# A change to a kernel

A Trainium2 kernel in Tile. Each change is traced through the code before it is run; then its result is given, and at the end why.

## The inputs

From the reference program:

~~~python
D_MODEL = 2048
BATCH = 1
SEQ = 512
DEPTH = 1
HEAD_DIM = 64
ATT_WIDTH = 1024
RWKV_WIDTH = 1024
MIX_WIDTH = ATT_WIDTH + RWKV_WIDTH
N_ATT_HEADS = ATT_WIDTH // HEAD_DIM
N_RWKV_HEADS = RWKV_WIDTH // HEAD_DIM
DIL_PATTERNS = ((128, 1), (512, 4), (2048, 16))
ATT_BLOCK = 128
ROPE_THETA = 10000.0
DECAY_LORA = 64
AAA_LORA = 64
GATE_LORA = 160
NORM_EPS = 1e-5
LNX_EPS = 64e-5
SHIFT_WIDTH = 3 * RWKV_WIDTH + DECAY_LORA + AAA_LORA + GATE_LORA
IN_WIDTH = 4 * ATT_WIDTH + SHIFT_WIDTH + RWKV_WIDTH
kernel_name = 'hymba_rwkv7_dilated_attention_hybrid'
_first_inputs = setup_inputs
_narrow_inputs = setup_inputs
~~~

The reference program's inputs, by name, type and shape:

~~~text
x: float32 [1, 512, 2048]
norm_g: float32 [1, 2048]
w_in: float32 [1, 2048, 8480]
shift_mu: float32 [1, 3360]
w0: float32 [1, 1024]
w2: float32 [1, 64, 1024]
a0: float32 [1, 1024]
a2: float32 [1, 64, 1024]
g2: float32 [1, 160, 1024]
k_k: float32 [1, 1024]
k_a: float32 [1, 1024]
r_k: float32 [1, 16, 64]
lnx_g: float32 [1, 1024]
lnx_b: float32 [1, 1024]
w_out: float32 [1, 2048, 2048]
final_g: float32 [2048]
~~~

## The kernel

This version passes the check below.

~~~python
import math
from contextlib import ExitStack
import numpy as np
import concourse.bass as bass
import concourse.tile as tile
from concourse import mybir
from concourse.masks import make_identity
from concourse._compat import with_exitstack
F32 = mybir.dt.float32
F32R = mybir.dt.float32r
I32 = mybir.dt.int32
AF = mybir.ActivationFunctionType
ALU = mybir.AluOpType
AX = mybir.AxisListType
PSUM = bass.MemoryType.PSUM
DRAM = bass.MemoryType.DRAM
P = 128
T = 512
D = 2048
KT = D // P
NP = 8
C = 64
NCH = T // C
KAPPA = math.exp(-0.5)
EPS = 1e-5
LNX_EPS = 64e-5
VB = 352
PV = {}
_o = 0
for _n, _c in (("mu", 25), ("mu_gl", 2), ("w0", 8), ("a0", 8), ("k_k", 8), ("k_a", 8),
               ("r_k", 8), ("lnx_g", 8), ("lnx_b", 8), ("norm_g", 16)):
    PV[_n] = _o
    _o += _c
NPV = _o
@with_exitstack
def hymba_kernel(ctx: ExitStack, tc: tile.TileContext, xT, x, wa, wb, wo, pv, w2a2, g2, fg,
                 cst, rope, amask, bmask, out):
    nc = tc.nc
    ctx.enter_context(tc.manual_schedule())
    V, S, G, TE = nc.vector, nc.scalar, nc.gpsimd, nc.tensor
    hp = ctx.enter_context(tc.tile_pool(name="hp", bufs=1))
    cp = ctx.enter_context(tc.tile_pool(name="cp", bufs=1))
    wp = ctx.enter_context(tc.tile_pool(name="wp", bufs=3))
    kp = ctx.enter_context(tc.tile_pool(name="kp", bufs=1))
    sp = ctx.enter_context(tc.tile_pool(name="sp", bufs=4))
    pm = ctx.enter_context(tc.tile_pool(name="pm", bufs=4, space=PSUM))
    pp = ctx.enter_context(tc.tile_pool(name="pp", bufs=4, space=PSUM))
    dp = ctx.enter_context(tc.tile_pool(name="dp", bufs=1, space=DRAM))
    K2N, K4N, RAWN, AHEAD = 22, 7, 2, 2
    def k2(shape, name, dt=F32):
        return kp.tile(shape, dt, tag="k2", bufs=K2N, name=name)
    def k4(shape, name, dt=F32):
        return kp.tile(shape, dt, tag="k4", bufs=K4N, name=name)
    def ps(name, shape=(P, 512)):
        return pp.tile(list(shape), F32, tag="ps", name=name)
    def small(shape, name, bufs=12, dt=F32):
        return sp.tile(shape, dt, tag=f"s{shape[1]}", bufs=bufs, name=name)
    pvt = cp.tile([P, NPV], F32, name="pvt")
    nc.scalar.dma_start(pvt, pv)
    def col(n, i):
        return pvt[:, PV[n] + i:PV[n] + i + 1]
    csts = cp.tile([P, 386], F32, name="csts")
    nc.scalar.dma_start(csts, cst)
    ident = csts[:, 0:128]
    maskmq = csts[:, 128:256]
    bones = csts[:, 256:384]
    hb2 = csts[:, 384:386]
    bmt = cp.tile([P, T], F32, name="bmt")
    nc.scalar.dma_start(bmt, bmask)
    dm = cp.tile([P, 256], F32, name="dm")
    nc.scalar.dma_start(dm, amask[:, 1280:1536])
    ones = cp.tile([P, P], F32, name="ones")
    V.memset(ones, 1.0)
    hw0 = cp.tile([P, 16], F32, name="hw0")
    V.tensor_scalar(hw0, pvt[:, PV["w0"]:PV["w0"] + 16], 0.5, None, ALU.mult)
    hth, htl = [], []
    rstd = cp.tile([P, T], F32, name="rstd")
    rtok = cp.tile([P, 4], F32, name="rtok")
    kt_b, xt_b = [], []
    def prologue():
        acc = k2([P, T], "acc")
        feed.load()
        for k in range(KT):
            xk = k2([P, T], f"xk{k}")
            nc.sync.dma_start(xk, xT[k])
            if k == 7:
                feed.load()
            hh = hp.tile([P, T], F32R, tag=f"hh{k}", name=f"hh{k}")
            hl = hp.tile([P, T], F32R, tag=f"hl{k}", name=f"hl{k}")
            S.activation(hh, xk, AF.Copy, scale=col("norm_g", k))
            V.scalar_tensor_tensor(hl, xk, col("norm_g", k), hh.bitcast(F32), ALU.mult, ALU.subtract)
            if k == 0:
                G.tensor_tensor(acc, xk, xk, ALU.mult)
                feed.split(0)
                feed.split(1)
            else:
                sq = k2([P, T], f"xsq{k}")
                S.activation(sq, xk, AF.Square)
                G.tensor_tensor(acc, acc, sq, ALU.add)
            if k == 7:
                feed.split(0)
                feed.split(1)
                feed.load()
                feed.load()
            hth.append(hh)
            htl.append(hl)
        start(rms(acc), 8.0)
        for i in range(2):
            kts = []
            for h in range(2):
                kt = cp.tile([P, NCH, C], F32, name=f"kt{i}{h}")
                G.tensor_copy(kt[H[h]], ident[H[h], H[h]][:, None, :].to_broadcast([64, NCH, C]))
                kts.append(kt)
            kt_b.append(kts)
            xt = cp.tile([P, NCH, C], F32, name=f"xtf{i}")
            G.memset(xt, 0.0)
            xt_b.append(xt)
    def rms(acc):
        pr = ps("pr")
        TE.matmul(pr, ones, acc, start=True, stop=True)
        V.tensor_scalar(rstd, pr, 1.0 / D, EPS, ALU.mult, ALU.add)
        prt = ps("prt")
        for t in range(4):
            TE.matmul(prt[:, t:t + 1], acc[:, t * P:(t + 1) * P], ones[:, 0:1], start=True, stop=True)
        V.tensor_scalar(rtok, prt[:, 0:4], 1.0 / D, EPS, ALU.mult, ALU.add)
        S.activation(rstd, rstd, AF.Sqrt)
        S.activation(rtok, rtok, AF.Sqrt)
        V.reciprocal(rstd, rstd)
        V.reciprocal(rtok, rtok)
        yield 0.9, 0.0
    chunks = []
    class Feeder:
        def __init__(self):
            self.loaded = self.split_done = self.taken = 0
            self.raw, self.hl = {}, {}
        def load(self):
            i = self.loaded
            if i >= len(chunks):
                return
            self.loaded += 1
            src, shape, name = chunks[i]
            n = shape[1] * shape[2]
            raw = wp.tile([P, 1024], F32, tag="raw", bufs=RAWN, name=f"raw{i}_{name}")
            nc.sync.dma_start(raw[:, :n].rearrange("p (a b) -> p a b", b=shape[2]), src)
            self.raw[i] = raw
        def split(self, part, nparts=2):
            i = self.split_done
            if i >= len(chunks) or i not in self.raw:
                return
            src, shape, name = chunks[i]
            n = shape[1] * shape[2]
            if part == 0:
                self.hl[i] = (wp.tile([P, 1024], F32R, tag="whi", name=f"whi{i}"),
                              wp.tile([P, 1024], F32R, tag="wlo", name=f"wlo{i}"))
            hi, lo = self.hl[i]
            sl = slice(part * n // nparts, (part + 1) * n // nparts)
            raw = self.raw[i]
            S.activation(hi[:, sl], raw[:, sl], AF.Copy)
            V.tensor_tensor(lo[:, sl], raw[:, sl], hi[:, sl].bitcast(F32), ALU.subtract)
            if part == nparts - 1:
                self.split_done += 1
                del self.raw[i]
        def get(self):
            i = self.taken
            self.taken += 1
            src, shape, name = chunks[i]
            n = shape[1] * shape[2]
            hi, lo = self.hl.pop(i)
            return (hi[:, :n].rearrange("p (a b) -> p a b", b=shape[2]),
                    lo[:, :n].rearrange("p (a b) -> p a b", b=shape[2]))
        def tick(self, j):
            if self.split_done < self.taken + AHEAD:
                if j in (1, 3):
                    self.split(j // 2)
            if j == 4 and self.loaded < self.split_done + RAWN:
                self.load()
    feed = Feeder()
    sides = []
    deferred = []
    def spend(us):
        for s_ in sides:
            s_[1] -= us
    def pump(us):
        spend(us)
        for s_ in list(sides):
            while s_[1] <= 0:
                try:
                    cost, wait = next(s_[0])
                except StopIteration:
                    sides.remove(s_)
                    break
                s_[1] = 0
                spend(cost)
                s_[1] = wait
    def start(gen, wait=0.0):
        sides.append([gen, wait])
    def after(n, fn):
        deferred.append([n, fn])
    def step(us):
        for d_ in list(deferred):
            d_[0] -= 1
            if d_[0] <= 0:
                deferred.remove(d_)
                d_[1]()
        pump(us)
    items = []
    def add_a(nt, name, fn):
        for kc in range(2):
            chunks.append((wa[nt, :, kc * 8:kc * 8 + 8, :], (P, 8, P), name))
        items.append(("a", name, fn))
    def add_v(b, fn):
        for kc in range(8):
            chunks.append((wb[b, :, kc * 2:kc * 2 + 2, :], (P, 2, VB), f"v{b}"))
        items.append(("v", b, fn))
    def add_o(nb, fn):
        for kc in range(8):
            chunks.append((wo[nb, :, kc * 2:kc * 2 + 2, :], (P, 2, 512), f"o{nb}"))
        items.append(("o", nb, fn))
    def add_call(fn):
        items.append(("c", None, fn))
    def run_main():
        for kind, name, fn in items:
            if kind == "c":
                fn()
            elif kind == "a":
                acc_ps = pm.tile([P, T], F32, tag="mm", name=f"mm_{name}")
                for kc in range(2):
                    hi, lo = feed.get()
                    for kk in range(8):
                        k = kc * 8 + kk
                        TE.matmul(acc_ps, hi[:, kk, :], hth[k], start=(k == 0), stop=False)
                        step(0.216)
                        TE.matmul(acc_ps, hi[:, kk, :], htl[k], start=False, stop=False)
                        step(0.216)
                        TE.matmul(acc_ps, lo[:, kk, :], hth[k], start=False, stop=(k == KT - 1))
                        feed.tick(kk)
                        step(0.216)
                after(2, lambda f=fn, a=acc_ps: f(a))
            else:
                n = VB if kind == "v" else 512
                pool, tag = (pp, "ps") if kind == "o" and name % 2 else (pm, "mm")
                acc_ps = [pool.tile([P, 512], F32, tag=tag, name=f"m{kind}{name}{t}") for t in range(4)]
                hs_, ls_ = (hth, htl) if kind == "v" else (mh, ml)
                for kc in range(8):
                    hi, lo = feed.get()
                    for kk in range(2):
                        k = kc * 2 + kk
                        for t in range(4):
                            o = acc_ps[t][:, 0:n]
                            tsl = slice(t * P, (t + 1) * P)
                            us = 0.216 * n / 512
                            TE.matmul(o, hs_[k][:, tsl], hi[:, kk, :], start=(k == 0), stop=False)
                            step(us)
                            TE.matmul(o, hs_[k][:, tsl], lo[:, kk, :], start=False, stop=False)
                            step(us)
                            TE.matmul(o, ls_[k][:, tsl], hi[:, kk, :], start=False, stop=(k == KT - 1))
                            feed.tick(kk * 4 + t)
                            step(us)
                after(2, lambda f=fn, a=acc_ps: f(a))
    def drain():
        while sides or deferred:
            step(1.0)
    def shift_evac(src, mu, name, rows=P, scaled=True):
        u = k2([P, T + 1], f"u_{name}")
        G.memset(u[:rows, 0:1], 0.0)
        if scaled:
            V.tensor_tensor(u[:rows, 1:T + 1], src, rstd[:rows], ALU.mult)
        else:
            S.copy(u[:rows, 1:T + 1], src)
        d = k2([P, T], f"d_{name}")
        G.tensor_tensor(d[:rows], u[:rows, 0:T], u[:rows, 1:T + 1], ALU.subtract)
        V.scalar_tensor_tensor(d[:rows], d[:rows], mu, u[:rows, 1:T + 1], ALU.mult, ALU.add)
        return d
    def flip_t(o, i, idn, row):
        if row == 0:
            TE.transpose(o, i, idn)
        else:
            TE.matmul(o, i, idn, start=True, stop=True)
    spill = {}
    def spill_out(key, t):
        d = dp.tile([P, T], F32, name=f"sp_{key}")
        nc.sync.dma_start(d, t)
        spill[key] = d
    H = [slice(0, 64), slice(64, 128)]
    state = {}
    scanned = set()
    def c3(t):
        return t.rearrange("p (c t) -> p c t", t=C)
    def pre(p, r, k, v):
        kt, xt = kt_b[p % 2], xt_b[p % 2]
        pc = slice(p * P, (p + 1) * P)
        wsl = cp.tile([P, P], F32, tag="w2a2s", bufs=2, name=f"w2a2_{p}")
        nc.sync.dma_start(wsl, w2a2[:, pc])
        kk = k2([P, T], f"kk{p}")
        S.activation(kk, k, AF.Copy, scale=col("k_k", p))
        sq = k2([P, T], f"sq{p}")
        S.activation(sq, kk, AF.Square)
        yield 0.0, 2.0
        pw = ps(f"pw{p}")
        TE.matmul(pw, wsl[0:64], tl[0:64], start=True, stop=True)
        sw = k2([P, T], f"sw{p}")
        S.activation(sw, pw, AF.Tanh, bias=hw0[:, p:p + 1], scale=0.5)
        V.tensor_scalar(sw, sw, 0.5, 0.5, ALU.mult, ALU.add)
        yield 0.86, 0.6
        pa = ps(f"pa{p}")
        TE.matmul(pa, wsl[64:128], tl[64:128], start=True, stop=True)
        a = k2([P, T], f"a{p}")
        S.activation(a, pa, AF.Tanh, bias=hw0[:, 8 + p:9 + p], scale=0.5)
        cum = k2([P, T], f"cum{p}")
        V.tensor_tensor_scan(cum, bmt, sw, 0.0, ALU.mult, ALU.add)
        V.tensor_scalar(a, a, 0.5, 0.5, ALU.mult, ALU.add)
        yield 0.86, 0.6
        pss = ps(f"pss{p}")
        TE.matmul(pss[0:2], hb2, sq, start=True, stop=True)
        W = k2([P, NCH, C + 1], f"W{p}")
        G.memset(W[:, :, 0:1], 1.0)
        S.activation(W[:, :, 1:C + 1], c3(cum), AF.Exp, scale=-KAPPA)
        wi = k2([P, NCH, C], f"wi{p}")
        S.activation(wi, c3(cum), AF.Exp, scale=KAPPA)
        sss = k2([2, T], f"sss{p}")
        S.copy(sss, pss[0:2])
        yield 0.86, 0.6
        ssd = dp.tile([2, T], F32, name=f"ssd{p}")
        nc.sync.dma_start(ssd, sss)
        ssb = sp.tile([P, 32], F32, tag="ssb", bufs=2, name=f"ssb{p}")
        for g in range(4):
            nc.sync.dma_start(ssb[32 * g:32 * g + 32, :], ssd.rearrange("h (b t) -> (h b) t", t=32))
        bt = k2([P, T], f"bt{p}")
        V.tensor_tensor(bt, kk, a, ALU.mult)
        while p >= 2 and p - 2 not in scanned:
            yield 0.0, 0.6
        wc = small([P, NCH], f"wc{p}")
        V.tensor_copy(wc[:, :, None], W[:, :, C:C + 1])
        F = [k4([P, NCH, P], f"F{h}_{p}") for h in range(2)]
        for h in range(2):
            G.tensor_tensor(F[h][H[h], :, C:P], c3(r)[H[h]], W[H[h], :, 1:C + 1], ALU.mult)
        for h in range(2):
            V.scalar_tensor_tensor(F[h][H[h], :, 0:C], c3(kk)[H[h]], -1.0, W[H[h], :, 0:C], ALU.mult, ALU.mult)
        V.tensor_tensor(c3(bt), c3(bt), wi, ALU.mult)
        yield 0.0, 1.3
        V.tensor_scalar(a, a, -1.0, col("k_a", p), ALU.add, ALU.mult)
        V.scalar_tensor_tensor(k, a, 1.0, k, ALU.add, ALU.mult)
        ktl = k2([P, T], f"ktl{p}")
        V.tensor_tensor(c3(ktl), c3(k), wi, ALU.mult)
        V.scalar_tensor_tensor(r, r, col("r_k", p), k, ALU.mult, ALU.mult)
        yield 0.0, 2.5
        mq = k4([P, NCH, P], f"mq{p}")
        mb = maskmq[:, None, :].to_broadcast([P, 4, P])
        for q in range(2):
            g1 = ps(f"g1_{p}{q}", (P, 4, P))
            for c4 in range(4):
                c = 4 * q + c4
                for h in range(2):
                    TE.matmul(g1[H[h], c4, :], bt[H[h], c * C:(c + 1) * C], F[h][H[h], c, :], start=True, stop=True)
            V.tensor_tensor(mq[:, 4 * q:4 * q + 4, :], g1, mb, ALU.mult)
            yield 1.0, 0.65
        md = dp.tile([2, NCH, 2, 32, 32], F32, name=f"md{p}")
        for h in range(2):
            for b in range(2):
                r0 = 64 * h + 32 * b
                nc.sync.dma_start(md[h, :, b].rearrange("c s t -> s c t"), mq[r0:r0 + 32, :, 32 * b:32 * b + 32])
        Mp = k4([P, 32, 32], f"Mp{p}")
        for g in range(4):
            nc.sync.dma_start(Mp[32 * g:32 * g + 32], md.rearrange("h c b s t -> (h c b) s t"))
        start(subst(p, Mp, ssb, xt), 6.0)
        for q in range(2):
            g2_ = ps(f"g2_{p}{q}", (P, 4, P))
            for c4 in range(4):
                c = 4 * q + c4
                for h in range(2):
                    TE.matmul(g2_[H[1 - h], c4, :], ktl[H[h], c * C:(c + 1) * C], F[h][H[h], c, :], start=True, stop=True)
            for h in range(2):
                V.tensor_tensor(F[h][H[1 - h], 4 * q:4 * q + 4, :], g2_[H[1 - h]], mb[H[1 - h]], ALU.mult)
            yield 1.0, 0.65
        A = [k2([P, NCH, C], f"A{h}_{p}") for h in range(2)]
        btok = k2([P, NCH, C], f"btok{p}")
        def tok(src, flip, name):
            t_ps = ps(name, (P, NCH, C))
            for c in range(NCH):
                for h in range(2):
                    ho = H[1 - h] if flip else H[h]
                    flip_t(t_ps[ho, c, :], src[H[h], c * C:(c + 1) * C], ident[H[h], H[h]], ho.start)
            return t_ps
        t_ps = tok(bt, False, f"tb{p}")
        S.copy(btok, t_ps)
        yield 0.8, 0.65
        t_ps = tok(ktl, True, f"tk{p}")
        for h in range(2):
            S.copy(kt[h][H[1 - h]], t_ps[H[1 - h]])
        yield 0.8, 0.65
        t_ps = tok(v, True, f"tv{p}")
        for h in range(2):
            S.copy(A[h][H[1 - h]], t_ps[H[1 - h]])
            G.memset(A[h][H[h], 0, :], 0.0)
        yield 0.8, 0.65
        pb = ps(f"pb{p}")
        TE.matmul(pb, bones, r, start=True, stop=True)
        bn = k2([P, T], f"bn{p}")
        V.tensor_tensor(bn, pb, v, ALU.mult)
        state[p] = dict(F=F, mq=mq, A=A, btok=btok, kt=kt, xt=xt, wc=wc, bn=bn)
        yield 0.86, 0.0
    def subst(p, Mp, ssb, xt):
        rn2 = sp.tile([P, 32], F32, tag="rn2", bufs=2, name=f"rn2_{p}")
        V.tensor_scalar(rn2, ssb, 1e-24, None, ALU.max)
        V.reciprocal(rn2, rn2)
        V.tensor_tensor(Mp, Mp, rn2[:, None, :].to_broadcast([P, 32, 32]), ALU.mult)
        XT = sp.tile([P, 8, 32], F32, tag="XT", bufs=2, name=f"XT{p}")
        tmp = sp.tile([P, 8, 32], F32, tag="Xtmp", bufs=2, name=f"Xtmp{p}")
        V.tensor_tensor(XT, dm.rearrange("p (c t) -> p c t", t=32), rn2[:, None, :].to_broadcast([P, 8, 32]), ALU.mult)
        yield 0.0, 1.5
        for j in range(31):
            n = 31 - j
            V.tensor_tensor(tmp[:, :, j + 1:32], XT[:, :, j:j + 1].to_broadcast([P, 8, n]),
                            Mp[:, j, j + 1:32][:, None, :].to_broadcast([P, 8, n]), ALU.mult)
            V.tensor_tensor(XT[:, :, j + 1:32], XT[:, :, j + 1:32], tmp[:, :, j + 1:32], ALU.add)
            if j % 2:
                yield 0.0, 0.6
        xd = dp.tile([2, NCH, 2, 32, 32], F32, name=f"xd{p}")
        xdf = xd.rearrange("h c b s t -> (h c b) s t")
        for g in range(4):
            nc.sync.dma_start(xdf[:, 8 * g:8 * g + 8, :], XT[32 * g:32 * g + 32])
        for h in range(2):
            for b in range(2):
                r0 = 64 * h + 32 * b
                nc.sync.dma_start(xt[r0:r0 + 32, :, 32 * b:32 * b + 32], xd[h, :, b].rearrange("c s t -> s c t"))
        yield 0.0, 7.0
        start(scan(p))
    HOP = 0.64
    def scan(p):
        st = state.pop(p)
        F, mq, A, btok, kt, xt, wc = (st[n] for n in ("F", "mq", "A", "btok", "kt", "xt", "wc"))
        Y = ps(f"Y{p}", (P, NCH, C))
        for c in range(NCH):
            sc = ps(f"sc{p}_{c}")
            for h in range(2):
                TE.matmul(sc[H[h], 0:64], F[h][:, c, 0:C], A[h][:, c, :], start=True, stop=True)
            R = small([P, C], f"R{p}_{c}")
            S.copy(R, sc[:, 0:64])
            yield 0.15, HOP
            for h in range(2):
                TE.matmul(sc[H[h], 64:128], xt[H[h], c, :], R[H[h]], start=True, stop=True)
            Tt = small([P, C], f"T{p}_{c}")
            V.tensor_copy(Tt, sc[:, 64:128])
            yield 0.15, HOP
            for h in range(2):
                TE.matmul(sc[H[h], 128:192], mq[64 * h:64 * h + 32, c, 0:C], Tt[64 * h:64 * h + 32, :], start=True, stop=True)
            Pt = small([P, C], f"P{p}_{c}")
            S.copy(Pt, sc[:, 128:192])
            yield 0.15, HOP
            for h in range(2):
                r0 = 64 * h + 32
                TE.matmul(sc[H[h], 192:256], xt[r0:r0 + 32, c, :], Pt[r0:r0 + 32, :], start=True, stop=True)
            U = small([P, C], f"U{p}_{c}")
            V.tensor_tensor(U, sc[:, 192:256], Tt, ALU.add)
            for h in range(2):
                TE.matmul(Y[H[h], c, :], F[h][:, c, C:P], A[h][:, c, :], start=True, stop=False)
            yield 0.3, HOP
            if c < NCH - 1:
                for h in range(2):
                    TE.matmul(sc[H[h], 256:320], kt[h][:, c, :], A[h][:, c, :], start=True, stop=False)
                for h in range(2):
                    TE.matmul(sc[H[h], 256:320], btok[H[h], c, :], U[H[h]], start=False, stop=True)
                V.tensor_scalar(A[0][H[0], c + 1, :], sc[H[0], 256:320], wc[H[0], c:c + 1], None, ALU.mult)
                S.activation(A[1][H[1], c + 1, :], sc[H[1], 256:320], AF.Copy, scale=wc[H[1], c:c + 1])
            for h in range(2):
                TE.matmul(Y[H[h], c, :], mq[H[h], c, C:P], U[H[h]], start=False, stop=True)
            yield 0.45, HOP
        scanned.add(p)
        mean = small([P, NCH], f"mean{p}")
        V.tensor_reduce(mean, Y, AX.X, ALU.add)
        V.tensor_scalar(mean, mean, -1.0 / 64, None, ALU.mult)
        yc = k2([P, NCH, C], f"yc{p}")
        V.tensor_tensor(yc, Y, mean[:, :, None].to_broadcast([P, NCH, C]), ALU.add)
        ysq = k2([P, NCH, C], f"ysq{p}")
        S.activation(ysq, yc, AF.Square)
        yield 0.0, 1.9
        var = small([P, NCH], f"var{p}")
        V.tensor_reduce(var, ysq, AX.X, ALU.add)
        V.tensor_scalar(var, var, 1.0 / 64, LNX_EPS, ALU.mult, ALU.add)
        yield 0.0, 0.6
        rs = yield from rsqrt(var, f"gn{p}")
        V.tensor_tensor(yc, yc, rs[:, :, None].to_broadcast([P, NCH, C]), ALU.mult)
        yield 0.0, 1.3
        pt = ps(f"yT{p}", (P, NCH, C))
        for c in range(NCH):
            for h in range(2):
                flip_t(pt[H[h], c, :], yc[H[h], c, :], ident[H[h], H[h]], 64 * h)
        yb = k2([P, T], f"yb{p}")
        S.activation(yb, pt.rearrange("p c t -> p (c t)"), AF.Identity, bias=col("lnx_b", p), scale=col("lnx_g", p))
        G.tensor_tensor(yb, yb, st["bn"], ALU.add)
        yield 0.8, 2.5
        spill_out(f"y{p}", yb)
    def rsqrt(vv, name):
        n = vv.shape[1]
        t = small([P, n], f"rt_{name}")
        y = small([P, n], f"ry_{name}")
        V.tensor_scalar(t.bitcast(I32), vv.bitcast(I32), 1, None, ALU.logical_shift_right)
        V.tensor_scalar(y.bitcast(I32), t.bitcast(I32), -1.0, float(0x5F3759DF), ALU.mult, ALU.add)
        for _ in range(4):
            V.tensor_tensor(t, y, y, ALU.mult)
            V.tensor_tensor(t, t, vv, ALU.mult)
            V.tensor_scalar(t, t, -0.5, 1.5, ALU.mult, ALU.add)
            V.tensor_tensor(y, y, t, ALU.mult)
            yield 0.0, 0.6
        return y
    rp, am = [], []
    def att_consts():
        for i in range(2):
            c_ = k2([P, T], f"rope{i}")
            nc.sync.dma_start(c_, rope[i])
            G.tensor_tensor(c_, c_, rstd, ALU.mult)
            rp.append(c_)
        for i, (o_, n_) in enumerate(((0, 384), (384, 384), (768, 512))):
            m_ = k2([P, T], f"am{i}")
            nc.sync.dma_start(m_[:, 0:n_], amask[:, o_:o_ + n_])
            am.append(m_)
    def att_mask(t):
        return (am[0][:, 0:128], am[0][:, 128:384], am[1][:, 0:384], am[2])[t]
    vt = []
    glt = {}
    def v_alloc():
        for t in range(4):
            vt.append(k4([P, 3 * VB], f"vt{t}"))
    def v_evac(b, acc_ps):
        for t in range(4):
            dst = vt[t][:, b * VB:(b + 1) * VB]
            if t % 2:
                S.activation(dst, acc_ps[t][:, 0:VB], AF.Copy, scale=rtok[:, t:t + 1])
            else:
                V.tensor_scalar(dst, acc_ps[t][:, 0:VB], rtok[:, t:t + 1], None, ALU.mult)
        if b == 2:
            start(gl32(), 1.5)
    def sig(dst, src):
        S.activation(dst, src, AF.Tanh, scale=0.5)
        V.tensor_scalar(dst, dst, 0.5, 0.5, ALU.mult, ALU.add)
    def gl32():
        pg = ps("pg32")
        for t in range(4):
            TE.transpose(pg[0:32, t * P:(t + 1) * P], vt[t][:, 1024:1056], ident)
        d = shift_evac(pg[0:32], col("mu_gl", 1)[0:32], "gl32", rows=32, scaled=False)
        g = cp.tile([32, T], F32, name="sgl32")
        sig(g, d[0:32])
        glt[1] = g
        yield 0.4, 0.0
    rots = {}
    def rope_evac(g, i, p_):
        j, half = divmod(i, 2)
        m = rots.setdefault((g, j), {})
        if half == 0:
            for n, rr in ((0, 0), (3, 1)):
                m[n] = k2([P, T], f"m{n}_{g}{j}")
                V.tensor_tensor(m[n], p_, rp[rr], ALU.mult)
        else:
            for n, rr in ((1, 1), (2, 0)):
                m[n] = k2([P, T], f"m{n}_{g}{j}")
                V.tensor_tensor(m[n], p_, rp[rr], ALU.mult)
            G.tensor_tensor(m[0], m[0], m[1], ALU.subtract)
            G.tensor_tensor(m[2], m[2], m[3], ALU.add)
            start(assemble(g, j, (m[0], m[2])), 3.5)
    pairs = {}
    def assemble(g, j, rot):
        nm = "qk"[j]
        raws = []
        for pr_ in range(2):
            raw_ = k2([P, T], f"{nm}a_{g}{pr_}")
            for h in range(2):
                for i in range(2):
                    s0 = 32 * (2 * pr_ + h)
                    d0 = 64 * h + 32 * i
                    nc.sync.dma_start(raw_[d0:d0 + 32, :], rot[i][s0:s0 + 32, :])
            raws.append(raw_)
        yield 0.0, 4.5
        for pr_ in range(2):
            hi = k2([P, T], f"{nm}h_{g}{pr_}", F32R)
            S.activation(hi, raws[pr_], AF.Copy)
            lo = k2([P, T], f"{nm}l_{g}{pr_}", F32R)
            V.tensor_tensor(lo, raws[pr_], hi.bitcast(F32), ALU.subtract)
            pairs.setdefault(2 * g + pr_, {}).update({(nm, 0): hi, (nm, 1): lo})
            yield 0.0, 1.0
        if j == 1:
            start(att(g))
    def att(g):
        units = [(2 * g + pr_, t) for pr_ in range(2) for t in range(4)]
        po, ssb_, pts = {}, {}, {}
        for u in range(len(units) + 2):
            cost = 0.0
            if u < len(units):
                pair, t = units[u]
                tl_ = pairs[pair]
                n = max(256, 128 * (t + 1))
                nv = 128 * (t + 1)
                tsl = slice(t * P, (t + 1) * P)
                for h in range(2):
                    sc = ps(f"s{pair}{h}{t}")
                    TE.matmul(sc[:, 0:n], tl_["q", 0][H[h], tsl], tl_["k", 0][H[h], 0:n], start=True, stop=False)
                    TE.matmul(sc[:, 0:n], tl_["q", 0][H[h], tsl], tl_["k", 1][H[h], 0:n], start=False, stop=False)
                    TE.matmul(sc[:, 0:n], tl_["q", 1][H[h], tsl], tl_["k", 0][H[h], 0:n], start=False, stop=True)
                    ss = k2([P, T], f"ss{pair}{h}{t}")
                    nm = small([P, 1], f"nm{pair}{h}{t}")
                    V.tensor_tensor_reduce(ss[:, 0:nv], sc[:, 0:nv], att_mask(t), -0.125, 3.0e38,
                                           ALU.add, ALU.min, accum_out=nm)
                    den = small([P, 1], f"den{pair}{h}{t}")
                    S.activation(ss[:, 0:nv], ss[:, 0:nv], AF.Exp, bias=nm, scale=-1.0, accum_out=den)
                    ssb_[u, h] = (ss, den)
                    cost += 3 * n * 0.00042
            if 1 <= u <= len(units):
                pair, t = units[u - 1]
                nv = 128 * (t + 1)
                for h in range(2):
                    ss, den = ssb_.pop((u - 1, h))
                    pt = ps(f"pt{pair}{h}{t}")
                    for j in range(t + 1):
                        TE.transpose(pt[:, j * P:(j + 1) * P], ss[:, j * P:(j + 1) * P], ident)
                    pts_ = k2([P, T], f"pts{pair}{h}{t}")
                    S.copy(pts_[:, 0:nv], pt[:, 0:nv])
                    pts[u - 1, h] = pts_
                    cost += 0.11 * (t + 1)
            if u >= 2:
                pair, t = units[u - 2]
                tsl = slice(t * P, (t + 1) * P)
                if t == 0:
                    po[pair] = pm.tile([P, T], F32, tag="mm", name=f"po{pair}")
                for j in range(t + 1):
                    for h in range(2):
                        hd = (2 * pair + h) * 64
                        TE.matmul(po[pair][H[h], tsl], vt[j][:, hd:hd + 64], pts[u - 2, h][:, j * P:(j + 1) * P],
                                  start=(j == 0), stop=(j == t))
                    cost += 0.25
                del pts[u - 2, 0], pts[u - 2, 1]
                if t == 3:
                    o = k2([P, T], f"o{pair}")
                    S.copy(o, po.pop(pair))
                    spill_out(f"o{pair}", o)
            yield cost, 1.6
            if u < len(units):
                for h in range(2):
                    ss, den = ssb_[u, h]
                    nv = 128 * (units[u][1] + 1)
                    V.reciprocal(den, den)
                    V.tensor_scalar(ss[:, 0:nv], ss[:, 0:nv], den, None, ALU.mult)
            yield 0.0, 1.6
    g128 = cp.tile([P, T], F32, name="sgl128")
    def gl128_evac(p_):
        sig(g128, shift_evac(p_, col("mu_gl", 0), "gl128"))
    mix = [None] * 16
    yl = {}
    def fetch_y(idx, key):
        y = k2([P, T], f"yl{idx}")
        nc.sync.dma_start(y, spill[key])
        yl[idx] = y
    def gate_g(p):
        pc = slice(p * P, (p + 1) * P)
        ga = cp.tile([P, P], F32, tag="g2a", bufs=2, name=f"g2a{p}")
        gb = cp.tile([32, P], F32, tag="g2b", bufs=2, name=f"g2b{p}")
        nc.sync.dma_start(ga, g2[0:128, pc])
        nc.sync.dma_start(gb, g2[128:160, pc])
        fetch_y(8 + p, f"y{p}")
        yield 0.0, 4.0
        pg = ps(f"pg{p}")
        TE.matmul(pg, ga, g128, start=True, stop=False)
        TE.matmul(pg, gb, glt[1], start=False, stop=True)
        V.tensor_tensor(yl[8 + p], yl[8 + p], pg, ALU.mult)
        yield 1.8, 0.0
    def gate(idx, z_ps):
        y = yl.pop(idx)
        z = k2([P, T], f"zz{idx}")
        V.tensor_tensor(z, z_ps, rstd, ALU.mult)
        th = k2([P, T], f"zt{idx}")
        S.activation(th, z, AF.Tanh, scale=0.5)
        V.scalar_tensor_tensor(th, th, 1.0, z, ALU.add, ALU.mult)
        V.scalar_tensor_tensor(y, th, 0.5, y, ALU.mult, ALU.mult)
        mix[idx] = y
    KO = list(range(8, 16)) + list(range(8))
    mh, ml = [], []
    def mix_split():
        for i, f in enumerate(KO):
            h_ = hp.tile([P, T], F32R, tag=f"hh{i}", name=f"mh{f}")
            l_ = hp.tile([P, T], F32R, tag=f"hl{i}", name=f"ml{f}")
            S.activation(h_, mix[f], AF.Copy)
            V.tensor_tensor(l_, mix[f], h_.bitcast(F32), ALU.subtract)
            mh.append(h_)
            ml.append(l_)
    fgt = []
    ssq = cp.tile([P, 16], F32, name="ssq")
    yt, xr = {}, {}
    def out_evac(nb, acc_ps):
        for t in range(4):
            y = k2([P, 512], f"y{nb}{t}")
            nc.sync.dma_start(y, x[t * P:(t + 1) * P, nb * 512:(nb + 1) * 512])
            xr[nb, t] = y
        for t in range(4):
            y = xr[nb, t]
            V.tensor_tensor(y, y, acc_ps[t], ALU.add)
            sqo = k4([P, 512], f"sqo{nb}{t}")
            S.activation(sqo, y, AF.Square, accum_out=ssq[:, t * 4 + nb:t * 4 + nb + 1])
            yt[t, nb] = y
    def final():
        for t in range(4):
            rs_ = small([P, 1], f"rs{t}")
            V.tensor_reduce(rs_, ssq[:, 4 * t:4 * t + 4], AX.X, ALU.add)
            V.tensor_scalar(rs_, rs_, 1.0 / D, EPS, ALU.mult, ALU.add)
            S.activation(rs_, rs_, AF.Sqrt)
            V.reciprocal(rs_, rs_)
            for nb in range(4):
                y = yt[t, nb]
                V.scalar_tensor_tensor(y, y, rs_, fgt[nb], ALU.mult, ALU.mult)
                nc.sync.dma_start(out[t * P:(t + 1) * P, nb * 512:(nb + 1) * 512], y)
    rkv = {}
    tlh = {}
    def lora_evac(p_):
        t_ = shift_evac(p_, col("mu", 24), "lora")
        S.activation(t_[0:64], t_[0:64], AF.Tanh)
        nonlocal tl
        tl = t_
    def rkv_evac(p, which, mi, p_):
        rkv[p, which] = shift_evac(p_, col("mu", mi), f"{which}{p}")
        if which == "v":
            start(pre(p, rkv.pop((p, "r")), rkv.pop((p, "k")), rkv.pop((p, "v"))), 1.0)
    tl = None
    add_a(0, "lora", lora_evac)
    for p in range(NP):
        add_a(1 + 8 + p, f"k{p}", lambda a, p=p: rkv_evac(p, "k", 8 + p, a))
        add_a(1 + p, f"r{p}", lambda a, p=p: rkv_evac(p, "r", p, a))
        add_a(1 + 16 + p, f"v{p}", lambda a, p=p: rkv_evac(p, "v", 16 + p, a))
    add_call(v_alloc)
    for b in range(3):
        add_v(b, lambda a, b=b: v_evac(b, a))
    add_call(att_consts)
    for g in range(4):
        for i in range(4):
            add_a(25 + 4 * g + i, f"qk{g}{i}", lambda a, g=g, i=i: rope_evac(g, i, a))
    add_a(41, "gl128", gl128_evac)
    for p in range(NP):
        add_call(lambda p=p: start(gate_g(p), 3.0))
        add_a(50 + p, f"z{8 + p}", lambda a, p=p: gate(8 + p, a))
    for p in range(NP):
        add_call(lambda p=p: fetch_y(p, f"o{p}"))
        add_a(42 + p, f"z{p}", lambda a, p=p: gate(p, a))
    def pre_out():
        drain()
        mix_split()
        for nb in range(4):
            f_ = k2([P, 512], f"fg{nb}")
            nc.sync.dma_start(f_, fg[nb * 512:(nb + 1) * 512][None, :].to_broadcast([P, 512]))
            fgt.append(f_)
    add_call(pre_out)
    for nb in range(4):
        add_o(nb, lambda a, nb=nb: out_evac(nb, a))
    prologue()
    run_main()
    drain()
    final()
def _consts():
    i = np.arange(P)
    cst = np.zeros((P, 386), np.float32)
    cst[:, 0:128] = np.eye(P)
    s = (i % 64)[:, None]
    t = np.arange(64)[None, :]
    cst[:, 128:192] = t > s
    cst[:, 192:256] = t >= s
    cst[:, 256:384] = (i[:, None] // 64) == (i[None, :] // 64)
    cst[:, 384:386] = (i[:, None] // 64) == np.arange(2)[None, :]
    inv = (np.float32(10000.0) ** (-np.arange(0, 64, 2, dtype=np.float32) / np.float32(64))).astype(np.float32)
    ang = np.arange(T, dtype=np.float32)[:, None] * inv[None, :]
    rope = np.stack([np.tile(np.cos(ang).T, (4, 1)), np.tile(np.sin(ang).T, (4, 1))]).astype(np.float32)
    am = np.zeros((P, 1536), np.float32)
    o = 0
    for tt in range(4):
        tq = (tt * P + i)[:, None]
        sk = np.arange(128 * (tt + 1))[None, :]
        d = tq - sk
        c = ((d >= 0) & (d <= 128)).astype(np.float64) + ((d >= 0) & (d % 4 == 0)) + ((d >= 0) & (d % 16 == 0))
        am[:, o:o + 128 * (tt + 1)] = np.where(c > 0, 8.0 * np.log(np.maximum(c, 1.0)), -1e30)
        o += 128 * (tt + 1)
    cg = (i // 32)[:, None, None]
    cc = np.arange(8)[None, :, None]
    t32 = np.arange(32)[None, None, :]
    am[:, 1280:1536] = (t32 == cg * 8 + cc).reshape(P, 256)
    bm = np.ones((P, T), np.float32)
    bm[:, ::C] = 0.0
    return cst, rope, am, bm
def _layout(inp):
    f = {k: np.asarray(v) for k, v in inp.items()}
    A = 1024
    w = f["w_in"][0]
    base = 4 * A
    cols = []
    lo0 = base + 3 * A
    cols.append(np.arange(lo0, lo0 + 128))
    for blk in range(3):
        for p in range(8):
            cols.append(base + blk * A + p * P + np.arange(P))
    h4 = np.arange(4)[:, None]
    i32 = np.arange(32)[None, :]
    for g in range(4):
        for j in range(2):
            for half in range(2):
                cols.append((j * A + (4 * g + h4) * 64 + half * 32 + i32).reshape(-1))
    cols.append(np.arange(lo0 + 128, lo0 + 256))
    for p in range(8):
        cols.append(3 * A + p * P + np.arange(P))
    zr = base + 3 * A + 288
    for p in range(8):
        cols.append(zr + p * P + np.arange(P))
    nt = len(cols)
    cols = np.concatenate(cols)
    wa = w[:, cols].reshape(KT, P, nt, P).transpose(2, 1, 0, 3)
    vcols = np.concatenate([2 * A + np.arange(A), lo0 + 256 + np.arange(32)])
    wb = w[:, vcols].reshape(KT, P, 3, VB).transpose(2, 1, 0, 3)
    wo = f["w_out"][0].reshape(KT, P, 4, 512)
    wo = wo[list(range(8, 16)) + list(range(8))].transpose(2, 1, 0, 3)
    mu = f["shift_mu"][0]
    pv = np.zeros((P, NPV), np.float32)
    def put(n, i, v):
        pv[:len(v), PV[n] + i] = v
    for i in range(24):
        put("mu", i, mu[i * P:(i + 1) * P])
    put("mu", 24, mu[3072:3200])
    put("mu_gl", 0, mu[3200:3328])
    put("mu_gl", 1, mu[3328:3360])
    for n in ("w0", "a0", "k_k", "k_a", "lnx_g", "lnx_b"):
        for i in range(8):
            put(n, i, f[n][0][i * P:(i + 1) * P])
    rk = f["r_k"][0].reshape(-1)
    for i in range(8):
        put("r_k", i, rk[i * P:(i + 1) * P])
    for i in range(16):
        put("norm_g", i, f["norm_g"][0][i * P:(i + 1) * P])
    x = f["x"][0]
    cst, rope, am, bm = _consts()
    arrs = dict(xT=x.T.reshape(KT, P, T), x=x, wa=wa, wb=wb, wo=wo, pv=pv,
                w2a2=np.concatenate([f["w2"][0], f["a2"][0]], 0), g2=f["g2"][0], fg=f["final_g"],
                cst=cst, rope=rope, amask=am, bmask=bm)
    return {k: np.ascontiguousarray(v) for k, v in arrs.items()}
def kernel(**inputs):
    import concourse.bacc as _bacc
    from concourse.bass_utils import run_bass_kernel_spmd as _run
    arrs = _layout(inputs)
    nc = _bacc.Bacc("TRN2", target_bir_lowering=False, num_devices=1)
    arrays, args = {}, []
    for name, a in arrs.items():
        arrays[f"in_{name}_dram"] = a
        args.append(nc.dram_tensor(f"in_{name}_dram", a.shape, mybir.dt.from_np(a.dtype), kind="ExternalInput").ap())
    args.append(nc.dram_tensor("out_0_dram", (T, D), F32, kind="ExternalOutput").ap())
    with tile.TileContext(nc) as tc:
        hymba_kernel(tc, *args)
    r = _run(nc, [arrays], core_ids=[0])
    return np.asarray(r.results[0]["out_0_dram"]).reshape(1, T, D)
~~~

## The check

Each version is built for the chip and then run in the instruction-level simulator with its race detector on. The run must end, and the outputs must be finite and agree with the reference within bounds. A version can fail by a data race, a semaphore race, a deadlock, NaN or inf, wrong values, a read of memory that it has not written, or a refusal by the build. The simulator fills memory that was never written with NaN and refuses most reads of bytes that still belong to an earlier tile. Tile gives a tile its slot at its first write; tiles of one tag take their slots in the order in which the code first writes them, while other ready work may be reordered; a deadlock over slots is found when the kernel is built. The race detector takes semaphore waits and drains, with what follows from them, as order. Queue order serves between TensorE's matmuls and transposes, except in the row-tile case below; on another engine it does not order a compute instruction's write after an earlier compute instruction's read, whatever the distance. It also counts as data races, when nothing orders them, two engines on one PSUM bank and 32-partition quadrant, reads included; two matmuls from different row tiles of one tiling mode into one bank and quadrant; and two Pool instructions in which different Q7 cores both read or both write the same 16 partitions, the cores being counted from each operand's start partition. A wait on an engine's compute instruction covers its earlier compute instructions. Most reads of SBUF or PSUM bytes last written under another tensor's name are refused, padding included.

## Change 1, to the kernel above

~~~diff
--- before.py
+++ after.py
@@ -46,7 +46,7 @@
     pm = ctx.enter_context(tc.tile_pool(name="pm", bufs=4, space=PSUM))
     pp = ctx.enter_context(tc.tile_pool(name="pp", bufs=4, space=PSUM))
     dp = ctx.enter_context(tc.tile_pool(name="dp", bufs=1, space=DRAM))
-    K2N, K4N, RAWN, AHEAD = 22, 7, 2, 2
+    K2N, K4N, RAWN, AHEAD = 22, 8, 2, 2
     def k2(shape, name, dt=F32):
         return kp.tile(shape, dt, tag="k2", bufs=K2N, name=name)
     def k4(shape, name, dt=F32):
@@ -238,6 +238,8 @@
                 after(2, lambda f=fn, a=acc_ps: f(a))
             else:
                 n = VB if kind == "v" else 512
+                while deferred and kind == "v":
+                    deferred.pop(0)[1]()
                 pool, tag = (pp, "ps") if kind == "o" and name % 2 else (pm, "mm")
                 acc_ps = [pool.tile([P, 512], F32, tag=tag, name=f"m{kind}{name}{t}") for t in range(4)]
                 hs_, ls_ = (hth, htl) if kind == "v" else (mh, ml)
@@ -283,7 +285,7 @@
         spill[key] = d
     H = [slice(0, 64), slice(64, 128)]
     state = {}
-    scanned = set()
+    scanned, solved = set(), set()
     def c3(t):
         return t.rearrange("p (c t) -> p c t", t=C)
     def pre(p, r, k, v):
@@ -399,22 +401,25 @@
         V.tensor_tensor(bn, pb, v, ALU.mult)
         state[p] = dict(F=F, mq=mq, A=A, btok=btok, kt=kt, xt=xt, wc=wc, bn=bn)
         yield 0.86, 0.0
+    SUBX = 7.0
     def subst(p, Mp, ssb, xt):
+        while p >= 1 and p - 1 not in solved:
+            yield 0.0, 0.6
         rn2 = sp.tile([P, 32], F32, tag="rn2", bufs=2, name=f"rn2_{p}")
         V.tensor_scalar(rn2, ssb, 1e-24, None, ALU.max)
         V.reciprocal(rn2, rn2)
         V.tensor_tensor(Mp, Mp, rn2[:, None, :].to_broadcast([P, 32, 32]), ALU.mult)
-        XT = sp.tile([P, 8, 32], F32, tag="XT", bufs=2, name=f"XT{p}")
-        tmp = sp.tile([P, 8, 32], F32, tag="Xtmp", bufs=2, name=f"Xtmp{p}")
+        XT = sp.tile([P, 8, 32], F32, tag="XT", bufs=1, name=f"XT{p}")
+        tmp = sp.tile([P, 8, 32], F32, tag="Xtmp", bufs=1, name=f"Xtmp{p}")
         V.tensor_tensor(XT, dm.rearrange("p (c t) -> p c t", t=32), rn2[:, None, :].to_broadcast([P, 8, 32]), ALU.mult)
         yield 0.0, 1.5
         for j in range(31):
             n = 31 - j
-            V.tensor_tensor(tmp[:, :, j + 1:32], XT[:, :, j:j + 1].to_broadcast([P, 8, n]),
+            G.tensor_tensor(tmp[:, :, j + 1:32], XT[:, :, j:j + 1].to_broadcast([P, 8, n]),
                             Mp[:, j, j + 1:32][:, None, :].to_broadcast([P, 8, n]), ALU.mult)
-            V.tensor_tensor(XT[:, :, j + 1:32], XT[:, :, j + 1:32], tmp[:, :, j + 1:32], ALU.add)
-            if j % 2:
-                yield 0.0, 0.6
+            G.tensor_tensor(XT[:, :, j + 1:32], XT[:, :, j + 1:32], tmp[:, :, j + 1:32], ALU.add)
+            yield 0.0, SUB0 + SUB1 * n
+        solved.add(p)
         xd = dp.tile([2, NCH, 2, 32, 32], F32, name=f"xd{p}")
         xdf = xd.rearrange("h c b s t -> (h c b) s t")
         for g in range(4):
@@ -423,44 +428,57 @@
             for b in range(2):
                 r0 = 64 * h + 32 * b
                 nc.sync.dma_start(xt[r0:r0 + 32, :, 32 * b:32 * b + 32], xd[h, :, b].rearrange("c s t -> s c t"))
-        yield 0.0, 7.0
+        yield 0.0, SUBX
         start(scan(p))
-    HOP = 0.64
+    HOP, SUB0, SUB1 = 0.86, 0.40, 0.04
     def scan(p):
+        while p not in state or (p >= 1 and p - 1 not in scanned):
+            yield 0.0, 0.6
         st = state.pop(p)
         F, mq, A, btok, kt, xt, wc = (st[n] for n in ("F", "mq", "A", "btok", "kt", "xt", "wc"))
+        xn = k2([P, T], f"xn{p}")
+        V.transpose(xn, xt.rearrange("p c t -> p (c t)"))
+        yield 0.0, 1.0
+        zp = ps(f"zp{p}", (P, NCH, C))
+        for c in range(NCH):
+            for h in range(2):
+                r0 = 64 * h
+                TE.matmul(zp[r0 + 32:r0 + 64, c, 0:32], mq[r0:r0 + 32, c, 32:64], xn[r0:r0 + 32, c * C:c * C + 32],
+                          start=True, stop=True)
+        zs = k2([P, NCH, 32], f"zs{p}")
+        S.copy(zs[32:64], zp[32:64, :, 0:32])
+        V.tensor_copy(zs[96:128], zp[96:128, :, 0:32])
+        yield 1.0, 1.1
+        for c in range(NCH):
+            for h in range(2):
+                r0 = 64 * h
+                TE.matmul(zp[r0:r0 + 32, c, 32:64], zs[r0 + 32:r0 + 64, c, :], xt[r0 + 32:r0 + 64, c, 32:64],
+                          start=True, stop=True)
+        S.copy(xt[0:32, :, 32:64], zp[0:32, :, 32:64])
+        V.tensor_copy(xt[64:96, :, 32:64], zp[64:96, :, 32:64])
+        yield 1.0, 1.1
         Y = ps(f"Y{p}", (P, NCH, C))
         for c in range(NCH):
             sc = ps(f"sc{p}_{c}")
             for h in range(2):
                 TE.matmul(sc[H[h], 0:64], F[h][:, c, 0:C], A[h][:, c, :], start=True, stop=True)
-            R = small([P, C], f"R{p}_{c}")
+            R = small([P, C], f"R{p}_{c}", bufs=4)
             S.copy(R, sc[:, 0:64])
             yield 0.15, HOP
             for h in range(2):
                 TE.matmul(sc[H[h], 64:128], xt[H[h], c, :], R[H[h]], start=True, stop=True)
-            Tt = small([P, C], f"T{p}_{c}")
-            V.tensor_copy(Tt, sc[:, 64:128])
-            yield 0.15, HOP
-            for h in range(2):
-                TE.matmul(sc[H[h], 128:192], mq[64 * h:64 * h + 32, c, 0:C], Tt[64 * h:64 * h + 32, :], start=True, stop=True)
-            Pt = small([P, C], f"P{p}_{c}")
-            S.copy(Pt, sc[:, 128:192])
-            yield 0.15, HOP
-            for h in range(2):
-                r0 = 64 * h + 32
-                TE.matmul(sc[H[h], 192:256], xt[r0:r0 + 32, c, :], Pt[r0:r0 + 32, :], start=True, stop=True)
-            U = small([P, C], f"U{p}_{c}")
-            V.tensor_tensor(U, sc[:, 192:256], Tt, ALU.add)
+            U = small([P, C], f"U{p}_{c}", bufs=4)
+            S.copy(U, sc[:, 64:128])
             for h in range(2):
                 TE.matmul(Y[H[h], c, :], F[h][:, c, C:P], A[h][:, c, :], start=True, stop=False)
-            yield 0.3, HOP
             if c < NCH - 1:
                 for h in range(2):
                     TE.matmul(sc[H[h], 256:320], kt[h][:, c, :], A[h][:, c, :], start=True, stop=False)
+            yield 0.45, HOP
+            if c < NCH - 1:
                 for h in range(2):
                     TE.matmul(sc[H[h], 256:320], btok[H[h], c, :], U[H[h]], start=False, stop=True)
-                V.tensor_scalar(A[0][H[0], c + 1, :], sc[H[0], 256:320], wc[H[0], c:c + 1], None, ALU.mult)
+                S.activation(A[0][H[0], c + 1, :], sc[H[0], 256:320], AF.Copy, scale=wc[H[0], c:c + 1])
                 S.activation(A[1][H[1], c + 1, :], sc[H[1], 256:320], AF.Copy, scale=wc[H[1], c:c + 1])
             for h in range(2):
                 TE.matmul(Y[H[h], c, :], mq[H[h], c, C:P], U[H[h]], start=False, stop=True)
~~~

### Trace

1. The diff, hunk by hunk.
- Hunk 1: `K4N` 7 to 8, one more slot of tag `k4`.
- Hunk 2: deferred evacuations are issued before a "v" item takes its four `mm` tiles.
- Hunk 3: new set `solved`.
- Hunk 4: `subst` idles until `p - 1` is solved; `XT` and `Xtmp` drop to one slot; the 31-step loop moves to GpSimd; yields lengthen.
- Hunk 5: `scan` idles on `state` and `scanned`; new `xn` (k2, VectorE transpose), `zp` (tag `ps`, one bank), `zs` (k2); two new matmul groups; copies into `xt`; `Tt` and `Pt` removed; `R` and `U` at four slots; the `kt` matmuls move ahead of the yield; the `A[0]` write moves to ScalarE.

2. SBUF per partition. The largest `k4` tile is `vt`, 3 × 352 × 4 = 4224 B: +4224. `XT` and `Xtmp` are 1024 B each, one slot fewer each: −2048. Tag `s64` is 256 B, 12 slots to 4: −2048. Net +128 B. Total: `hp` 32 × 2048 = 65536; `wp` 2 × 4096 + 6 × 4096 = 32768; `k2` 22 × 2080 (`W` is 8 × 65 × 4) = 45760; `k4` 33792; `cp`, assuming 32 B padding, 448 + 1568 + 2048 + 1024 + 512 + 64 + 2048 + 32 + 8192 + 4096 + 2048 + 2048 + 3 × 1024 = 27200; `sp` 2048 + 512 + 1024 + 384 + 384 = 4352. Sum 209408 B against about 212992 B (208 KiB). It fits by some 3.5 KiB.

3. Hunk 2 calls `fn(a)` earlier in trace order, after the last matmul of the previous item. The data read is complete in program order, and the `mm` slots come free sooner.

4. `subst` on GpSimd. `tmp`, `XT` and `Mp` are in SBUF, all start at partition 0 and cover 128, so each Q7 core keeps its own 16 partitions for every operand. At j = 0, n = 31, columns 1:32; at j = 15, 16:32; at j = 30, n = 1, column 31. Each `tmp` range is written before it is read. Can the single `XT` slot be reused early? `solved.add(p)` and the four DMAs out of `XT` sit in the same generator step, so the first write of `XT{p+1}` is traced after its last reader. `SUB0` and `SUB1` are bound before any generator runs.

5. `xn`. `xt` was fully written by `G.memset(xt, 0.0)`, and the diagonal blocks by DMA. The VectorE transpose works in 32×32 blocks, SBUF to SBUF, [128, 512]: legal. From p = 2 the blocks `xt[0:32, :, 32:64]` hold values left by `p - 2`. These transpose into `xn[0:32, c*64+32:c*64+64]`, which is never read; only `c*C:c*C+32` is. They are overwritten before the chunk loop.

6. Algebra. With X1, X2 the diagonal blocks and M12 = `mq[r0:r0+32, c, 32:64]`, the old code gave U = xtᵀR plus X2ᵀ M12ᵀ X1ᵀ R1 on rows 32:64. New first group: M12ᵀ · X1ᵀ = (X1 M12)ᵀ = `zs`. Second group: `zs`ᵀ · X2 = X1 M12 X2 = X12, stored in the upper right block. Then xtᵀR has rows 32:64 equal to X12ᵀR1 + X2ᵀR2, the same term. The old extra on rows 0:32 passed through `xt[r0+32.., 0:32]`, which is zero. The values agree.

7. First `zp` group, positions. h = 0: operands at partitions 0:32, output 32:64 (quadrant 1). h = 1: operands at 64:96, output 96:128 (quadrant 3). Row tiles 0 and 64 write different quadrants. The copies `S.copy(zs[32:64], zp[32:64, ...])` and `V.tensor_copy(zs[96:128], zp[96:128, ...])` read quadrants 1 and 3, written over columns 0:32 of all eight chunks.

8. Second group. h = 0: operands at 32:64, output 0:32 (quadrant 0). h = 1: operands at 96:128, output 64:96 (quadrant 2). No quadrant is shared with the first group or with the other head. `zs` is read only on 32:64 and 96:128, both written. Are the positions legal? The Trainium skill, "TensorE: Matmul & The Clock Gate", allows tile positions at 0/32/64/96 that match the start partitions, and they match here. The same page carries a remark that quadrant 3 is unsupported in an `xbus_sel` table. That remark stands against its measured 4×4 packing, so an output starting at 96 is a residual build risk, not a shown fault.

9. Chunk loop, bank of `sc`, per quadrant pair H[h]. Order for c = 0: F matmul (K = 128) to 0:64; `S.copy(R)`; xt matmul (K = 64) to 64:128, which reads `R` and so follows the first through ScalarE; `S.copy(U, sc[:, 64:128])`; then `TE.matmul(sc[H[h], 256:320], kt..., start=True)`. Does this write collide with the `U` copy? The Trainium skill, "PSUM — Partial Sum Buffer", makes two engines on one bank and quadrant an error even at disjoint columns. Both accesses are on one tile, and Tile serialises a same-bank pair of engines within a tensor, so the `kt` matmul waits on the copy, which waited on the xt matmuls. That chain also orders the row tile 64 write against the full-array one.

10. Accumulation across the yield. The `kt` matmul opens 256:320; `btok` follows with `start=False`. Between them no `start=True` lands in this bank: `Y` and other side generators use other live tiles. `Y` keeps its pattern: start at chunk c, accumulate with `mq`, and only then start c + 1. For c = 7 both `sc` groups are skipped and `Y` closes. `kt` (K = 128) and `btok` (K = 64) are of different tiling modes.

11. ScalarE neighbours. The two `A` activations read `sc` on H[0] and H[1] and write chunk c + 1 of different tiles; `wc` is a [64, 1] scale at the matching start partition. `R` and `U` alternate over four `s64` slots; scans are now serial, and each is released by TensorE reads within its own chunk.

12. Slots and deadlock. The schedule follows trace order, so a slot whose last reader is traced later deadlocks the build. `subst` now lasts 31 × 0.4 + 0.04 × 496 = 32 µs plus about 9. `scan` lasts about 8 × (2.6 + 1.05) + 5 = 35 µs. An item triple is 3 × 48 × 0.216 = 31 µs plus side costs. `k4` per p: `F` × 2, `mq`, `Mp`. `pre(p)` blocks before `F` until `p - 2` is scanned, so two generations hold 6 tiles plus 2 `Mp` = 8. With four `vt` tiles written at the first `v_evac`, p = 6 and 7 alive would need more than 8; that write comes about 15 µs after item `v7`, when p = 6 still holds F, mq, and `pre(7)` may want four more. The count is 3 + 4 + 4 = 11 at worst. Whether it binds depends on trace timing: `vt` lives until attention ends, leaving four slots, so `F7` must be traced after generation 6 releases or before `vt`, with the `vt` writes then blocking VectorE and ScalarE ahead of `scan(6)`.

13. Testing that. `pre(7)` starts at T0; its `F` comes near T0 + 6 if 5 is scanned, `mq` and `Mp` by T0 + 14. `v_evac(0)` is traced at T0 + 14.3 plus side costs, about T0 + 25. `scan(6)` began about 60 µs after `pre(6)`, itself some 50 µs before T0, so near T0 + 10 at best, ending near T0 + 45 or later. At T0 + 25 live `k4` tiles are F6 × 2, mq6, F7 × 2, mq7, Mp7 = 7; one slot is free and four `vt` tiles are written. `vt1` on ScalarE needs a slot released only by later `scan(6)` or `subst(7)` work, and `scan(6)` needs ScalarE copies queued behind it; `vt2` blocks VectorE likewise. `Mp7` frees one slot through GpSimd; `vt2` and `vt3` still lack theirs. If the chain lags so that `pre(7)` allocates after `vt`, it has 5 scanned, 3 + 4 live, and needs four with one free, while `scan(6)` is traced later on the same engines.

14. Weighing. Values, operands, banks and space close. The `k4` count of steps 12 and 13 does not close on either ordering; the timings are estimates. The longer `subst` makes the overlap likely. A slot deadlock found at build is the forecast; a refusal over partition 96 ranks second.

Verdict before the run: it deadlocks (chance of passing: 36 in 100).

### Result

The version deadlocked.

~~~text
DeadlockException: Deadlock detected!
Tile raw62_v1_5841 (needed by I-5842, InstDMACopy from kernel.py::144) is waiting for a slot of tag 'raw' of pool 'wp' (bufs=2); all of that tag's slots are held by raw60_v1_5701, raw61_v1_5768.
Tile vt2_5088 (needed by I-5794, InstTensorScalarPtr from kernel.py::548) is waiting for a slot of tag 'k4' of pool 'kp' (bufs=8); all of that tag's slots are held by F0_6_4569, F0_7_5226, F1_6_4570, F1_7_5227, mq6_4647, mq7_5295, vt0_5086, vt1_5087.
If the tiles on a line above must be live at the same time, raise bufs= for their tag or give some of them another tag.
  line 863, in kernel: with tile.TileContext(nc) as tc:
~~~

## Trying a fix

Steps 12 and 13 found it: `vt2` lacks a `k4` slot; `F0_6`, `F1_6`, `mq6`, generation 7's three and `vt0`, `vt1` fill eight. `scan(6)` must be traced before `v_evac(0)`; waiting before item `v1` still lets `v0` run beside it.

~~~diff
--- before.py
+++ after.py
@@ -239,4 +239,6 @@
             else:
                 n = VB if kind == "v" else 512
+                while kind == "v" and name and NP - 2 not in scanned:
+                    pump(1.0)
                 while deferred and kind == "v":
                     deferred.pop(0)[1]()
~~~

After `scanned` holds 6, at most `F0_7`, `F1_7`, `mq7`, `Mp7` and four `vt` tiles are live: eight of eight. `pump` leaves the deferred `v_evac(0)` untouched, and no side generator there needs an `mm` slot. No space is added. The `k2` and `ps` counts, or a race in the new `zp` work that the deadlock hid, remain the risk, though the counts look sufficient. Chance of passing: 74 in 100.

The patched version passed the check.

The pass confirms that tracing side work through `scanned.add(6)` before `v_evac(0)` lets eight `k4` slots suffice; the patched version was not run on a chip. The patch cures the fault for the check by an explicit condition. It gives up tracing `v1` matmuls beside unfinished `scan(6)` chunks and keeps the rest of the change. `v2` meets the same condition, already true. The pass does not prove the forecast's peak counts, and no hunk was tested alone.

## Why change 1 failed

A tile takes its slot at its first write, by the check's description. Where no other slot of the tag can come free, work that releases one must therefore not queue behind the write that waits for it. Before the change nothing guarded these lines explicitly: with the shorter `subst`, and with scans that did not wait for one another, seven slots sufficed, which the trace timing allowed but no line ensured. The guard now supplies that order.

On a chip. The build stops while the instructions are being ordered, so no program exists and nothing reaches a chip.

The trace in hindsight. Step 13 decided it, on the `k4` count opened in step 12. Step 12 is false in "that write comes about 15 µs after item `v7`", and step 13 in "T0 + 14.3": item `v0` has 8 × 2 × 4 × 3 = 192 matmuls of 0.216 × 352 / 512 = 0.1485 µs, so `v_evac(0)` is traced some 28.5 µs plus side costs after `v7`, twice the figure given. Step 12 is also too broad in "a slot whose last reader is traced later deadlocks the build": in the kernel before the change, which passes, the first matmul of `v1` is traced before `v_evac(0)` reads the `mm` slots it needs; the reader must also wait for the waiting work, by queueing behind it or through other work that waits for it. Step 2 counts `pvt` at 448 B, though 99 × 4 = 396 B pads to 416, and leaves out `ssq` at 64 B; the sum is 32 B higher and still fits. The other times of step 13 were estimates. The patched version clears step 8's partition 96 risk for the build, since it keeps those matmuls.

To carry over. When a change lengthens or serialises side generators in a kernel traced in a manual order, list the tiles of each shared tag still live at the first write of the next long-lived group, and compare the sum with `bufs`. Check whether their releasing instructions are traced after that write and also queue behind it, or behind work that waits for it. Where both may hold, put an explicit condition on the released generation before the write.
